# A change to a kernel

A Trainium2 kernel in raw Bass. Each change is traced through the code before it is run; then its result is given, and at the end why.

## The inputs

From the reference program:

~~~python
D_MODEL = 1024
BATCH = 1
SEQ = 512
DEPTH = 1
DEC_BATCH = 8
DEC_SEQ = 8
PAST_LEN = 4096
PAGE_SIZE = 128
GLA_HEADS = 4
GLA_DK = (D_MODEL // 2) // GLA_HEADS
GLA_DV = D_MODEL // GLA_HEADS
GLA_GATE_RANK = 16
GLA_TAU = 16.0
HGRN_EXPAND = 128
HGRN_HEADS = D_MODEL // HGRN_EXPAND
HGRN_DV = D_MODEL // HGRN_HEADS
LB_FLOOR = 1e-20
D_FF = ((8 * D_MODEL // 3 + 255) // 256) * 256
CHUNK = 64
EPS = 1e-6
SPLIT_SIZES = (
    GLA_HEADS * GLA_DK,
    GLA_HEADS * GLA_DK,
    GLA_HEADS * GLA_DV,
    GLA_HEADS * GLA_DV,
    GLA_GATE_RANK,
    HGRN_HEADS * HGRN_EXPAND,
    HGRN_HEADS * HGRN_EXPAND,
    HGRN_HEADS * HGRN_DV,
    HGRN_HEADS * HGRN_DV,
    D_MODEL,
    D_MODEL,
)
D_IN = sum(SPLIT_SIZES)
kernel_name = "gla_hgrn2_parallel_decoder_step"
_drawn_inputs = setup_inputs
def setup_inputs(seed: int = 0) -> dict:
    key = jax.random.key(seed)
    ks = jax.random.split(key, 16)
    f32 = jnp.float32
    nrm = lambda k, s, sc: jax.random.normal(k, s, f32) * sc
    gain = lambda k, s: 1.0 + 0.05 * jax.random.normal(k, s, f32)
    return {
        "x_prompt": nrm(ks[0], (BATCH, SEQ, D_MODEL), 1.0),
        "x_sample": nrm(ks[1], (DEC_BATCH, DEC_SEQ, D_MODEL), 1.0),
        "state_gla": nrm(ks[2], (DEPTH, DEC_BATCH, GLA_HEADS, GLA_DK, GLA_DV), 0.5),
        "state_hgrn": nrm(ks[3], (DEPTH, DEC_BATCH, HGRN_HEADS, HGRN_EXPAND, HGRN_DV), 0.5),
        "norm_mix_pre": gain(ks[4], (DEPTH, D_MODEL)),
        "norm_mix_post": gain(ks[5], (DEPTH, D_MODEL)),
        "norm_ffn_pre": gain(ks[6], (DEPTH, D_MODEL)),
        "norm_ffn_post": gain(ks[7], (DEPTH, D_MODEL)),
        "w_in": nrm(ks[8], (DEPTH, D_MODEL, D_IN), D_MODEL ** -0.5),
        "gla_w_lr2": nrm(ks[9], (DEPTH, GLA_GATE_RANK, GLA_HEADS * GLA_DK), GLA_GATE_RANK ** -0.5),
        "gla_b_lr": nrm(ks[10], (DEPTH, GLA_HEADS * GLA_DK), 0.1),
        "gla_onorm": gain(ks[11], (DEPTH, GLA_DV)),
        "hgrn_lb": nrm(ks[12], (DEPTH, HGRN_HEADS * HGRN_EXPAND), 0.5),
        "hgrn_onorm": gain(ks[13], (DEPTH, HGRN_DV)),
        "w_out": nrm(ks[14], (DEPTH, D_MODEL, D_MODEL), D_MODEL ** -0.5),
        "w_ffn_in": nrm(jax.random.fold_in(ks[15], 0), (DEPTH, D_MODEL, 2 * D_FF), D_MODEL ** -0.5),
        "w_ffn_out": nrm(jax.random.fold_in(ks[15], 1), (DEPTH, D_FF, D_MODEL), D_FF ** -0.5),
    }
def setup_inputs(seed=0):
    import zlib
    import numpy as np
    out = dict(_drawn_inputs(seed))
    spreads = {}
    factors = {}
    for name, (base, spread) in spreads.items():
        noise = np.random.default_rng([zlib.crc32(name.encode()), seed]).standard_normal(out[name].shape)
        drawn = base * np.exp(spread * noise) if base else spread * noise
        out[name] = __import__('jax').numpy.asarray(drawn.astype(out[name].dtype))
    for name, factor in factors.items():
        out[name] = (out[name] * factor).astype(out[name].dtype)
    return out
~~~

## The kernel

This version passes the check below. Parts that the changes do not touch are left out, as marked.

~~~python
from contextlib import ExitStack
import concourse.bass as bass
import concourse.mybir as mybir
ALU = mybir.AluOpType
ACT = mybir.ActivationFunctionType
F32 = mybir.dt.float32
F32R = mybir.dt.float32r
I32 = mybir.dt.int32
P = 128
D = 1024
KT = D // P
TP, NB, SL = 512, 8, 8
TS = NB * SL
T = TP + TS
HT = T // 2
C = 128
NC = TP // C
NT = NC + 1
# ... lines 19 to 27 left out
G = GH
ENDS = [0]
for _w in (512, 512, 1024, 1024, GR, 1024, 1024, 1024, 1024, 1024, 1024):
    ENDS.append(ENDS[-1] + _w)
GQ, GK, GV, GG, GLR, HQ, HF, HI, HG, GA, GB = ENDS[:-1]
UNITS = [(HF, 256, 0), (HF, 256, 1), (GK, 128, 0), (GQ, 128, 0), (HQ, 256, 0), (HQ, 256, 1),
         *[("v", q, q) for q in range(4)],
         (GA, 256, 0), (GG, 256, 0), (GA, 256, 1), (GG, 256, 1),
         (GB, 256, 0), (HG, 256, 0), (GB, 256, 1), (HG, 256, 1)]
NU = len(UNITS)
# ... lines 38 to 43 stand in the diff
KPAIRS = FT // 2
ND = 2 * KPAIRS
ORDER = (NC, 0, 1, 2, 3)
OUT_BANK = ((0, 1, 2, 3, 4), (5, 6, 7, 0, 1))
TURN_BANK = (2, 4, 6, 2, 4)
SET = ((6, 7, 2, 3), (0, 1, 4, 5))
F_BANK = {(0, 4): 6, (0, 0): 7, (0, 1): 2, (0, 2): 3, (0, 3): 0, (1, 4): 1, (1, 0): 4, (1, 1): 5, (1, 2): 6, (1, 3): 7}
# ... lines 51 to 56 left out
PRODUCT_NO = {im: r for r, im in enumerate(PAIR_ORDER)}
# ... lines 58 to 77 left out
NRAW, NSPL = 2, 3
# ... lines 79 to 101 left out
def build(nc, x_prompt, x_sample, state_gla, state_hgrn, norm_mix_pre, norm_mix_post, norm_ffn_pre,
# ... lines 103 to 107 left out
    def sem(name):
        return keep.enter_context(nc.semaphore(name))
    x_hi = sb("x_hi", [P, KT, T], F32R)
    x_lo = sb("x_lo", [P, KT, T], F32R)
    w_raw_t = sb("w_raw_t", [P, NRAW, KT, P])
    w_hi_t = sb("w_hi_t", [P, NSPL, KT, P], F32R)
    w_lo_t = sb("w_lo_t", [P, NSPL, KT, P], F32R)
    ident = sb("ident", [P, P])
    eps_c = sb("eps_c", [P, 1])
    one_c = sb("one_c", [P, 1])
    gain = sb("gain", [P, 2, KT])
    stat = sb("stat", [P, 2, NT])
    h_t = sb("h_t", [P, NT, D])
    ps = keep.enter_context(nc.psum_tensor("ps", [P, 8, 512], F32))
    def proj(u):
        return ps[:, 2 * (u % 2):2 * (u % 2) + 2, 0:HT]
    def out_bank(half, c):
        return ps[:, OUT_BANK[half][c], :]
    def slot(j, name):
        first = 4 + 2 * PLACE[j, name][0]
        return ps[:, first:first + 2, :].rearrange("p a b -> p (a b)")
# ... lines 129 to 132 left out
    w_lo = sem("w_lo")
    low_s = sem("low_s")
    unit_done = sem("unit_done")
    unit_free = sem("unit_free")
    step_done = sem("step_done")
    step_free = [sem("step_free0"), sem("step_free1")]
    small = sem("small")
    consts = sem("consts")
# ... lines 141 to 147 stand in the diff
    turned = sem("turned")
    x_hi_s = sem("x_hi_s")
    x_lo_s = sem("x_lo_s")
    lb_a = sem("lb_a")
    lb_d = sem("lb_d")
    st_in = sem("st_in")
    st_out = sem("st_out")
# ... lines 155 to 180 left out
    win_v, wout_v, wf1_v, wf2_v = v2(w_in), v2(w_out), v2(w_ffn_in), v2(w_ffn_out)
# ... lines 182 to 185 left out
    tok = lambda c: P if c < NC else TS
# ... lines 187 to 189 left out
    def load_unit(eng, u, src, nk=KT):
        eng.dma_start(w_raw_t[:, u % NRAW, 0:nk, :], src).then_inc(w_raw[u % NRAW], 16)
    def rows(t):
        return t.rearrange("p k n -> p (k n)").rearrange("p (a n) -> p a n", a=2)
    def load_out(eng, u):
        half, kp = divmod(u - UB, KT // 2)
        eng.dma_start(rows(w_raw_t[:, u % NRAW, :, :]),
                      wout_v[:, 2 * kp:2 * kp + 2, half * HALF:(half + 1) * HALF]).then_inc(w_raw[u % NRAW], 16)
    def load_values(eng, u, j, q):
        out = rows(w_raw_t[:, u % NRAW, :, :])
        for i, col in enumerate((GV, HI)):
            eng.dma_start(out[:, :, i * DVG:(i + 1) * DVG],
                          win_v[:, 2 * q:2 * q + 2, col + j * DVG:col + (j + 1) * DVG]).then_inc(w_raw[u % NRAW], 16)
# ... lines 203 to 206 left out
    def split_hi(u, nk=KT):
        nc.scalar.activation(w_hi_t[:, u % NSPL, 0:nk, :], w_raw_t[:, u % NRAW, 0:nk, :],
                             ACT.Copy).then_inc(w_hi, 1)
    def split_lo(u, nk=KT):
        nc.vector.tensor_tensor(w_lo_t[:, u % NSPL, 0:nk, :], w_raw_t[:, u % NRAW, 0:nk, :],
                                w_hi_t[:, u % NSPL, 0:nk, :].bitcast(F32), ALU.subtract).then_inc(w_lo, 1)
    def unit_passes(u, out, hi, lo, nk=KT, first=True, last=True, ready=None):
        todo = [(w, x, k) for k in range(nk) for w, x in ((w_lo_t, hi), (w_hi_t, lo), (w_hi_t, hi))]
        for i, (w, x, k) in enumerate(todo):
# ... lines 216 to 221 left out
    xh = lambda k, q: x_hi[:, k, q * HT:(q + 1) * HT]
    xl = lambda k, q: x_lo[:, k, q * HT:(q + 1) * HT]
    merged = sb("merged", [P, KT, T])
    sa = ExitStack()
    A = lambda name, shape, dt=F32: sb(name, shape, dt, sa)
    Am = A("Am", [P, NC * 3, C])
    As = A("As", [P, 3, TS])
    Q = A("Q", [P, 3, T])
    O = A("O", [P, 4, T])
# ... lines 231 to 248 left out
    ones = A("ones", [P, P])
# ... lines 250 to 255 left out
    x_both = A("x_both", [P, KT, P], F32R)
    k_flat = k_t[:, :, :].rearrange("p a b -> p (a b)")
    kblk = [t[:, :, :].rearrange("p a b -> p (a b)")[:, 0:NB * P].rearrange("p (b d) -> p b d", b=NB) for t in (T3, B)]
    over, at = {1: Z[:, :, :]}, 0
    for L in (2, 4, 8, 16, 32, 64, 128):
        blocks = (T if L <= SL else TP) // L
        over[L] = B[:, :, :].rearrange("p a b -> p (a b)")[:, at:at + 3 * blocks].rearrange("p (h n) -> p h n", h=3)
# ... lines 263 to 276 stand in the diff
    def sqo(j, d):
        return E2[:, d, :] if d < 2 else norm_rows(j)[d - 2]
    def rs(j, h):
        return norm_rows(j)[(2, 0, 1)[h]]
    def rs_two(j):
        return Q[:, 0:2, :] if j == G - 1 else k_flat[:, 0:2 * T].rearrange("p (a t) -> p a t", a=2)
    def in_parts(j):
# ... lines 284 to 290 left out
    def out_w(u, hi):
        if u - UB in (3, 4, 5, 7):
            return (xe_hi if hi else xe_lo)[:, {3: 0, 4: 1, 5: 2, 7: 0}[u - UB], 0:D].rearrange("p (a n) -> p a n", a=2)
        slot = (UB + 1 if u == UB + 6 else u) % NSPL
        return rows((w_hi_t if hi else w_lo_t)[:, slot, :, :])
    def out_hi(act, u):
        act.wait_ge(w_raw[u % NRAW], loaded(u))
        act.activation(out_w(u, True), rows(w_raw_t[:, u % NRAW, :, :]), ACT.Copy).then_inc(w_hi, 1)
    def out_lo(dve, u):
        dve.wait_ge(w_hi, u + 1)
        dve.tensor_tensor(out_w(u, False), rows(w_raw_t[:, u % NRAW, :, :]), out_w(u, True).bitcast(F32), ALU.subtract).then_inc(w_lo, 1)
    def out_part(pe, u, c, kk, first, last):
        half, kp = divmod(u - UB, KT // 2)
        k = 2 * kp + kk
        cols = slice(c * P, (c + 1) * P) if c < NC else slice(T - P, T)
        hi, lo = out_w(u, True), out_w(u, False)
        for i, (x, w) in enumerate(((x_hi, lo), (x_lo, hi), (x_hi, hi))):
# ... lines 308 to 313 left out
    def ss_rows(i, b):
        first = TS * (i % 2) + 32 * (b // 4)
        return slice(first, first + 32)
# ... lines 317 to 328 left out
    fa = work[:, 0:2 * T].rearrange("p (a n) -> p a n", a=2)
    fu = work[:, 2 * T:4 * T].rearrange("p (a n) -> p a n", a=2)
    fs = work[:, 4 * T:5 * T]
    part = sb("part", [P, 2, NT])
    blocks = ExitStack()
    block = blocks.enter_context(nc.Block())
    @block.sync
# ... lines 336 to 344 stand in the diff
            sp.dma_start(t, v).then_inc(small, 16)
        for j in range(G):
            for n, (col, width, t) in enumerate(UNITS):
                if j == 0 and n == 0:
                    continue
                u = j * NU + n + 1
                sp.wait_ge(w_lo, u)
                if col == "v":
                    load_values(sp, u, j, t)
                else:
                    first = j * width + col + t * P
                    load_unit(sp, u, win_v[:, :, first:first + P])
        for u in range(UB, UB + 5):
            sp.wait_ge(w_lo, u)
            load_out(sp, u)
    @block.gpsimd
    def _(pool):
        n = 0
        for t in (ident, ones, mask, rowm):
            ins = nc.gpsimd.memset(t[:], 0.0 if t is ident else 1.0)
            ins.then_inc(consts, 1)
            n += 1
        pool.wait_ge(consts, n)
        nc.gpsimd.affine_select(out=ident[:], in_=ident[:], compare_op=ALU.not_equal, fill=1.0, base=0,
                                pattern=[[-1, P]], channel_multiplier=1).then_inc(consts, 1)
        n += 1
        nc.gpsimd.tensor_copy(ones_r[:, :], ones[:, :]).then_inc(consts, 1)
        n += 1
        pool.wait_ge(w_raw[0], loaded(0))
        nc.gpsimd.tensor_copy(w_hi_t[:, 0, :, :], w_raw_t[:, 0, :, :]).then_inc(w_hi, 1)
        pool.wait_ge(w_hi, 1)
        nc.gpsimd.tensor_tensor(w_hi_t[:, 0, :, GR:2 * GR], w_raw_t[:, 0, :, 0:GR], w_hi_t[:, 0, :, 0:GR].bitcast(F32),
                                ALU.subtract).then_inc(low_s, 1)
        pool.wait_ge(low_s, 1)
        nc.gpsimd.tensor_copy(w_hi_t[:, 0, :, 2 * GR:4 * GR], w_hi_t[:, 0, :, 0:2 * GR].bitcast(F32)).then_inc(w_lo, 2)
        pool.wait_ge(w_raw[1], loaded(1))
        nc.gpsimd.tensor_copy(w_hi_t[:, 1, :, :], w_raw_t[:, 1, :, :]).then_inc(w_hi, 1)
        pool.wait_ge(w_hi, 2)
        nc.gpsimd.tensor_tensor(w_lo_t[:, 1, :, :], w_raw_t[:, 1, :, :], w_hi_t[:, 1, :, :].bitcast(F32), ALU.subtract).then_inc(w_lo, 1)
        pool.wait_ge(consts, n)
        for i, L in enumerate(LEVELS):
            m = mask[:, i, :].rearrange("p (a r) -> p a r", r=L)
            nc.gpsimd.affine_select(out=m, in_=m, compare_op=ALU.is_ge, fill=0.0, base=0,
                                    pattern=[[-2 * L, C // 2 // L], [0, L]], channel_multiplier=1).then_inc(consts, 1)
            n += 1
            pool.wait_ge(consts, n)
            nc.gpsimd.affine_select(out=m, in_=m, compare_op=ALU.is_ge, fill=0.0, base=L - 1,
                                    pattern=[[2 * L, C // 2 // L], [0, L]], channel_multiplier=-1).then_inc(consts, 1)
            n += 1
        nc.gpsimd.affine_select(out=rowm[:], in_=rowm[:], compare_op=ALU.is_ge, fill=0.0, base=0,
                                pattern=[[-SL, 2 * NB]], channel_multiplier=1).then_inc(consts, 1)
        n += 1
        pool.wait_ge(consts, n)
        nc.gpsimd.affine_select(out=rowm[:], in_=rowm[:], compare_op=ALU.is_ge, fill=0.0, base=SL - 1,
                                pattern=[[SL, 2 * NB]], channel_multiplier=-1).then_inc(consts, 1)
        n += 1
        pool.wait_ge(consts, n)
        nc.gpsimd.tensor_tensor(rowm[:, 0:NB], rowm[:, 0:NB], rowm[:, NB:2 * NB], ALU.add).then_inc(consts, 1)
        n += 1
        for t in (Am[:], As[:]):
            nc.gpsimd.memset(t, 0.0).then_inc(consts, 1)
            n += 1
        assert n == CONSTS, n
        pool.wait_ge(turned, NT)
# ... lines 409 to 412 left out
        def store_states(j):
# ... lines 414 to 421 left out
            if in_parts(j):
                pool.wait_ge(sq_hi, j + 1)
                for h in (1, 2):
                    nc.gpsimd.tensor_tensor(square_part(j, h, False), norm_rows(j)[h - 1], square_part(j, h, True).bitcast(F32),
                                            ALU.subtract).then_inc(sq_lo, 1)
# ... lines 427 to 429 left out
        def add_squares(j):
            pool.wait_ge(o_sq, j * 4 + 2)
            nc.gpsimd.tensor_tensor(E2[:, 0, :], E2[:, 0, :], E2[:, 1, :], ALU.add).then_inc(sq_sum, 1)
            if in_parts(j):
                pool.wait_ge(sq_sum, summed(j) - 2)
                nc.gpsimd.tensor_copy(square_part(j, 0, True), E2[:, 0, :]).then_inc(sq_sum, 1)
                pool.wait_ge(sq_sum, summed(j) - 1)
# ... lines 437 to 445 stand in the diff
            pool.wait_ge(st_out, j * 80 + 80)
            load_states(j + 1)
        store_states(G - 1)
    @block.scalar
# ... lines 450 to 468 stand in the diff
        split_hi(2)
        act.wait_ge(lb_d, 1)
        act.activation(lb[:, 1, :], lb[:, 1, :], ACT.Exp).then_inc(lb_a, 1)
        act.wait_ge(lb_d, 2)
        act.activation(lb[:, 5, :], lb[:, 5, :], ACT.Ln, scale=-1.0, bias=one_c[:, :]).then_inc(lb_a, 1)
        act.wait_ge(unit_done, 1)
        act.activation(halves(glr[:, :]), glr_out[0:4 * GR], ACT.Copy).then_inc(unit_free, 1)
# ... lines 476 to 480 left out
        def evacuate(j, n):
            src = proj(j * NU + n + 1)
            act.wait_ge(unit_done, j * NU + n + 2)
            if n < 2:
                act.activation(halves(Z[:, 1 + n, :]), src, ACT.Copy).then_inc(unit_free, 1)
            elif n == 2:
                act.activation(halves(K[:, 0, :]), src, ACT.Copy).then_inc(unit_free, 1)
            elif n < 6:
                act.activation(halves(Q[:, n - 3, :]), src, ACT.Copy,
                               scale=float(P) ** -0.5 if n == 3 else 1.0).then_inc(unit_free, 1)
            elif n % 2 == 0:
                act.wait_ge(gate_s, j * 4 + (n - GATE0) // 2 + 1)
                act.activation(halves(E2[:, 0, :]), src, ACT.Sigmoid).then_inc(unit_free, 1)
            else:
                act.activation(halves(E2[:, 1, :]), src, ACT.Sigmoid)
                act.activation(halves(Gt[:, (n - GATE0) // 2, :]), src, ACT.Copy).then_inc(unit_free, 1)
                act.drain().then_inc(gate_in, 1)
        def spread(h):
            for b in range(NB):
                ins = act.activation(kblk[h][:, b, :], k_t[:, NC, h * P:(h + 1) * P], ACT.Copy, scale=rowm[:, b:b + 1])
            ins.then_inc(kblk_s, 1)
        def values(j, i):
# ... lines 503 to 505 left out
            else:
                act.wait_ge(unit_done, j * NU + GATE0 + 1)
            if c < NC:
                ins = act.activation(v_t[:, c, :], ps[:, V_BANK[c], :], ACT.Copy)
# ... lines 510 to 513 left out
            else:
                act.activation(v_swap_t[0:TS, :], ps[TS:P, V_BANK[c], :], ACT.Copy)
                act.activation(v_swap_t[TS:P, :], ps[0:TS, V_BANK[c], :], ACT.Copy).then_inc(v_swap, 1)
        def output(j, d):
            freed(act.activation(O[:, d, :], step(j, f"o{d}")[:, 0:T], ACT.Copy), j, f"o{d}")
        def squares(j, d0):
            act.drain()
            for d in (d0, d0 + 1):
                act.activation(sqo(j, d), O[:, d, :], ACT.Square)
                act.drain().then_inc(o_sq, 1)
            if d0 == 2 and in_parts(j):
                for h in (1, 2):
                    ins = act.activation(square_part(j, h, True), norm_rows(j)[h - 1], ACT.Copy)
                ins.then_inc(sq_hi, 1)
        def norm(j, heads):
            for h in heads:
                s = step(j, f"norm{h}")
                freed(act.activation(halves(rs(j, h)), s.rearrange("p (a b) -> p a b", a=2)[:, :, 0:HT], ACT.Ln, scale=1.0 / (DVG if h == 0 else P), bias=eps_c[:, :]), j, f"norm{h}")
            act.drain()
            for h in heads:
                act.activation(rs(j, h), rs(j, h), ACT.Exp, scale=-0.5).then_inc(rst, 1)
        def decays(j):
            s = step(j, "decay")
            freed(act.activation(halves(Z[:, 0, :]), s.rearrange("p (a b) -> p a b", a=2)[:, :, 0:HT],
                                 ACT.Identity, bias=blr4[:, j:j + 1]), j, "decay")
# ... lines 539 to 541 left out
            act.activation(T3[:, :, :], T3[:, :, :], ACT.Exp, scale=-1.0)
            act.drain()
            act.activation(T3[:, :, :], T3[:, :, :], ACT.Ln, bias=one_c[:, :]).then_inc(z_abs, 1)
        def early_hi(k):
            act.activation(x_hi[:, k, :], merged[:, k, :], ACT.Copy).then_inc(m_hi, 1)
        def keys(j):
            act.wait_ge(l_dve, j + 1)
            act.activation(Z[:, 0, :], B[:, 0, :], ACT.Exp, scale=1.0 / TAU)
# ... lines 550 to 561 left out
        for j, n in SLOTS[:G * NU]:
            if j < G:
                u = j * NU + n + 3
                act.wait_ge(w_raw[u % NRAW], loaded(u))
                act.wait_ge(unit_done, u - 2)
# ... lines 567 to 580 left out
            if j < G:
# ... lines 582 to 591 left out
                if n == 15:
                    turn_k(j)
                    if j == 0:
                        act.wait_ge(consts, CONSTS)
# ... lines 596 to 633 left out
        for k in range(KT - 2, KT):
            act.wait_ge(merged_s, G + 1 + k - (KT - 2))
            early_hi(k)
    @block.vector
    def _(dve):
        dve.memset(eps_c[:, :], EPS)
        dve.memset(one_c[:, :], 1.0)
        dve.memset(stat[:, :, :], 1.0).then_inc(setup, 1)
        dve.drain().then_inc(unit_free, 1)
        dve.drain().then_inc(step_free[0], 1)
# ... lines 644 to 664 stand in the diff
        dve.tensor_tensor(lb[:, 1, :], gain[:, 1, :], gain[:, 1, :], ALU.subtract).then_inc(lb_d, 1)
        dve.wait_ge(lb_a, 1)
        dve.reciprocal(lb[:, 2, :], lb[:, 1, :])
        dve.drain()
        dve.tensor_tensor(lb[:, 1, :], lb[:, 1, :], lb[:, 2, :], ALU.mult)
        dve.drain()
        dve.tensor_tensor(lb[:, 3, :], lb[:, 1, :], lb[:, 1, :], ALU.subtract)
# ... lines 672 to 685 left out
        def log_decays(j):
            dve.wait_ge(z_abs, j + 1)
            dve.scalar_tensor_tensor(B[:, :, :], Z[:, :, :], 0.0, T3[:, :, :], ALU.min, ALU.subtract)
# ... lines 689 to 691 left out
            dve.tensor_tensor(K[:, 1:3, :], B[:, 1:3, :], Z[:, 1:3, :], ALU.subtract).then_inc(l_dve, 1)
        def block_decays(j):
# ... lines 694 to 697 left out
            for L in LEVELS:
                n = over[2 * L].shape[2]
                two = over[L][:, :, 0:2 * n].rearrange("p h (n b) -> p h n b", b=2)
                dve.tensor_tensor(over[2 * L].rearrange("p h (n o) -> p h n o", o=1), two[:, :, :, 0:1], two[:, :, :, 1:2], ALU.mult)
# ... lines 702 to 704 left out
        def level_next(j, i):
# ... lines 706 to 719 left out
            dve.tensor_tensor(qf, qf, first.broadcast_to(shape), ALU.mult)
            ins = dve.tensor_tensor(kf, kf, behind.broadcast_to(shape), ALU.mult)
            ins.then_inc(lvl if i < NL - 1 else qs, 1)
        def level_take(j, i):
# ... lines 724 to 736 left out
            ins = dve.copy_predicated(
                Am[:, :, :].rearrange("p h (a b) -> p h a b", b=2 * L)[:, :, :, L:2 * L],
                m.broadcast_to([P, 3 * NC, n, L]),
                s[:, 0:3 * NC * C // 2].rearrange("p (h a r) -> p h a r", a=n, r=L))
            if L <= 4:
                n = TS // 2 // L
# ... lines 743 to 758 left out
        def gate(j, t):
# ... lines 760 to 762 left out
            dve.scalar_tensor_tensor(Gt[:, t, :], Gt[:, t, :], onm[:, min(t, 2):min(t, 2) + 1], E2[:, 0, :],
                                     ALU.mult, ALU.mult).then_inc(gate_s, 1)
# ... lines 765 to 782 left out
        def sample_states(j, i):
# ... lines 784 to 786 left out
            for b, o in state_places(i):
                st = ssg[:, b, :] if h == 0 else ssh[:, b, h - 1, :]
                ins = dve.scalar_tensor_tensor(st, st, dec[:, h, NC + b:NC + b + 1],
                                               s[:, o:o + w], ALU.mult, ALU.add)
            freed(ins, j, f"ss{i}")
            dve.drain().then_inc(ss_s, 1)
        def early_lo(k):
            dve.wait_ge(m_hi, k + 1)
            dve.tensor_tensor(x_lo[:, k, :], merged[:, k, :], x_hi[:, k, :].bitcast(F32), ALU.subtract).then_inc(m_lo, 1)
        def gated(j, d):
            dve.wait_ge(o_sq, j * 4 + d + 2)
            dve.tensor_tensor(O[:, d:d + 2, :], O[:, d:d + 2, :], Gt[:, d:d + 2, :], ALU.mult)
            dve.drain()
        for j, n in SLOTS:
            if j < G:
# ... lines 802 to 805 left out
                if n == GATE0:
                    dve.wait_ge(v_swap, j + 1)
                    freed(dve.tensor_tensor(v_t[:, NC, :], ps[:, V_BANK[NC], :], v_swap_t, ALU.add), j, "v")
# ... lines 809 to 812 left out
                if n == 7:
                    if j == 0:
                        dve.wait_ge(consts, CONSTS)
                    diagonal(j)
                    dve.tensor_tensor(Q[:, :, :], Q[:, :, :], Z[:, :, :], ALU.mult).then_inc(lvl, 1)
# ... lines 818 to 825 left out
            if 0 < j < G:
# ... lines 827 to 835 left out
                if n == 4:
                    dve.wait_ge(rst, (j - 1) * 3 + 2)
                    dve.tensor_tensor(O[:, 2:4, :], O[:, 2:4, :], rs_two(j - 1), ALU.mult)
                if n == 5:
                    dve.wait_ge(rst, (j - 1) * 3 + 3)
                    dve.tensor_tensor(O[:, 0:2, :], O[:, 0:2, :], rs(j - 1, 0).rearrange("p (o t) -> p o t", o=1).broadcast_to([P, 2, T]), ALU.mult)
                    dve.drain()
                    dve.tensor_tensor(merged[:, 2 * j - 2:2 * j, :], O[:, 0:2, :], O[:, 2:4, :], ALU.add).then_inc(merged_s, 1)
# ... lines 844 to 846 left out
        for k in range(2, KT - 2):
# ... lines 848 to 859 left out
        dve.tensor_tensor(O[:, 2:4, :], O[:, 2:4, :], rs_two(G - 1), ALU.mult)
        dve.wait_ge(rst, (G - 1) * 3 + 3)
        for i in range(2):
            dve.tensor_tensor(O[:, i, :], O[:, i, :], rs(G - 1, 0), ALU.mult)
            if i == 1:
                early_lo(KT - 2)
            dve.drain()
            dve.tensor_tensor(merged[:, KT - 2 + i, :], O[:, i, :], O[:, 2 + i, :], ALU.add).then_inc(merged_s, 1)
# ... lines 868 to 896 stand in the diff
            pe.wait_ge(step_free[where], uses + 1)
            if name == "decay":
                for q in range(2):
                    m = nc.tensor.matmul(s[:, q * 512:q * 512 + HT], wlr4[2 * GR * q:2 * GR * (q + 1), j * P:(j + 1) * P],
                                         glr[2 * GR * q:2 * GR * (q + 1), q * HT:(q + 1) * HT], start=True, stop=True)
            elif name == "diag":
                pe.wait_ge(qk_in, j + 1)
                for a in range(3 * NT):
                    c, h = divmod(a, 3)
                    for t in range(0, tok(c), STRIP):
                        cols = slice(c * C + t, c * C + t + STRIP)
                        m = nc.tensor.matmul(s[t:t + STRIP, a * STRIP:(a + 1) * STRIP], K[:, h, cols], Q[:, h, cols], start=True, stop=True)
            elif name[:5] == "level":
# ... lines 910 to 925 left out
                if L <= 4:
                    for h in range(3):
                        o = 3 * NC * C // 2 + h * TS // 2
                        for t in range(0, TS, STRIP):
                            m = nc.tensor.matmul(s[t:t + STRIP, o + t // 2:o + (t + STRIP) // 2], K[:, h, TP + t:TP + t + STRIP],
                                                 second(Q[:, h, TP + t:TP + t + STRIP], L), start=True, stop=True)
            elif name[:2] == "kt":
# ... lines 933 to 935 left out
                for a in (range(8) if i == 0 else range(8, 3 * NT)):
                    c, h = divmod(a, 3)
                    m = nc.tensor.transpose(s[0:tok(c), (a % 8) * P:(a % 8 + 1) * P], K[:, h, c * P:c * P + tok(c)], ident[:, :])
            elif name[:2] == "ds":
                i = int(name[2:])
                pe.wait_ge(k_tok, j + 1)
                for c in (2 * i, 2 * i + 1):
                    for h, (a, b) in enumerate(((0, 256), (256, 384), (384, 512))):
                        o = (c % 2) * 512
                        m = nc.tensor.matmul(s[:, o + a:o + b], k_t[:, c, h * P:(h + 1) * P], v_t[:, c, a:b], start=True, stop=True)
            elif name[0] == "o":
                d = int(name[1:])
                h = head_of[d]
                cols = slice(d * P, (d + 1) * P)
# ... lines 950 to 966 left out
            elif name[:4] == "norm":
# ... lines 968 to 970 left out
                elif in_parts(j):
# ... lines 972 to 975 left out
                if j == 0 and h == 0:
                    pe.wait_ge(consts, CONSTS)
                for q in range(2):
                    half = slice(q * HT, (q + 1) * HT)
                    if in_parts(j):
                        for hi in (False, True):
                            m = nc.tensor.matmul(s[:, q * 512:q * 512 + HT], ones_r[:, :], square_part(j, h, hi)[:, half], start=not hi, stop=hi)
                    else:
                        m = nc.tensor.matmul(s[:, q * 512:q * 512 + HT], ones[:, :], sqo(j, (0, 2, 3)[h])[:, half], start=True, stop=True)
            elif name in ("ss0", "ss2"):
# ... lines 986 to 996 left out
            elif name in ("ss1", "ss3"):
                return
            m.then_inc(step_done, 1)
        def value_unit(j, q):
            u = j * NU + V0 + q + 1
            pe.wait_ge(w_lo, u + 2)
# ... lines 1003 to 1005 left out
            hi, lo = (rows(t[:, u % NSPL, :, :]) for t in (w_hi_t, w_lo_t))
            for i, c in enumerate(V_ORDER):
# ... lines 1008 to 1013 left out
                for kk in range(2):
                    k = 2 * q + kk
                    if c < NC:
                        todo += [(x_hi[:, k, tokens(c)], lo[:, kk, :]), (x_lo[:, k, tokens(c)], hi[:, kk, :]), (x_hi[:, k, tokens(c)], hi[:, kk, :])]
                    else:
                        todo += [(x_both[:, k, :], lo[:, kk, :]), (x_both[:, k, :], hi[:, kk, :])]
                for t, (x, w) in enumerate(todo):
                    m = nc.tensor.matmul(ps[:, V_BANK[c], :], x, w, start=q == 0 and t == 0, stop=q == 3 and t == len(todo) - 1)
                if q == 3 and i < NT - 1:
                    m.then_inc(v_done, 1)
            m.then_inc(unit_done, 1)
# ... lines 1025 to 1036 stand in the diff
                for c in range(NC):
                    for kk in range(2):
                        out_part(nc.tensor, UB + n, c, kk, n == 0 and kk == 0, kk == 1)
            for h, name in slot_steps(j, n):
                do_step(h, name)
    a32_flat = a32[:, :, :].rearrange("p k n -> p (k n)")
    merged_flat = merged[:, :, :].rearrange("p k n -> p (k n)")
    def place(row, n, first=0):
        return a32_flat[:, row * T + first:row * T + first + n]
    g_post = place(0, D)
    g_pre = place(2, D)
    hn = place(4, 3 * D).rearrange("p (s d) -> p s d", s=3)
    msq = place(10, D)
    mt = a32[:, FT - KT:FT, :]
    quarter = lambda ap: ap.rearrange("p (k n) -> p k n", k=KT // 2)
    sums = {"s1": quarter(place(4, 2 * T, 2 * D)), "s2": quarter(place(12, 2 * T)), "s3": quarter(place(0, 2 * T)),
            "s4": quarter(place(2, 2 * T))}
    x_raw = {"a11": mt[:, 0:4, 0:HT], "a12": mt[:, 4:8, 0:HT], "a21": mt[:, 0:4, HT:T], "a22": mt[:, 4:8, HT:T]}
    def operand(name, hi):
        at = X_PLACE[name]
        if at < 4:
            return (x_hi if hi else x_lo)[:, 2 * at:2 * at + 2, :].rearrange("p a n -> p (a n)").rearrange("p (k n) -> p k n", k=4)
        return quarter((xe_hi if hi else xe_lo)[:, at - 4, :])
    raw_even = merged_flat[:, 0:2 * D].rearrange("p (u k n) -> p u k n", u=2, k=KT)
    w_sums = merged_flat[:, 2 * D:4 * D].rearrange("p (s k n) -> p s k n", s=4, k=4)
    def raw_pair(i):
        return w_raw_t[:, :, :, :] if i % 2 == 1 else raw_even
    def ring(slot, hi):
        if slot < NSPL:
            return (w_hi_t if hi else w_lo_t)[:, slot, :, :]
        return (w2_hi if hi else w2_lo)[:, 0:KT, :]
    def group(i, g, hi):
        if g == "g1":
            return (w2_hi if hi else w2_lo)[:, KT:KT + 4, :]
# ... lines 1071 to 1080 left out
    def bank(i, m):
        return ps[:, SET[i % 2][BANK[m]], 0:HT]
# ... lines 1083 to 1086 left out
        before = mine[mine.index((i, g)) - 1]
# ... lines 1088 to 1093 left out
    m_half0 = work[:, 0:NT * HALF].rearrange("p (t n) -> p t n", t=NT)
# ... lines 1095 to 1166 left out
    def _(sp):
        def load_pair(i, u, first):
            sp.dma_start(raw_pair(i)[:, u, :, :], wf1_v[:, :, first:first + P]).then_inc(pair_raw[i % 2], 16)
        def load_rows(n):
            half, kp = divmod(n, KPAIRS)
            sp.dma_start(rows(w_raw_t[:, n % NRAW, :, :]),
                         wf2_v[:, 2 * kp:2 * kp + 2, half * HALF:(half + 1) * HALF]).then_inc(d_raw[n % NRAW], 16)
        sp.wait_ge(m_lo, KT // 2)
        load_pair(0, 0, 0)
        load_pair(0, 1, FF)
        for u in range(UB + 5, UC):
            sp.wait_ge(w_lo, u)
            load_out(sp, u)
            if u == UB + 5:
                sp.wait_ge(step_done, NO[G - 1, "o3"] + 1)
                sp.dma_start(g_post, norm_mix_post.partition_broadcast(P).rearrange("p o d -> p (o d)")).then_inc(g_post_in, 16)
        sp.wait_ge(st_out, 80 * G)
        for c in range(NT):
            sp.dma_start(h_t[0:tok(c), c, :], xp_v[c] if c < NC else xs_v).then_inc(h_in[c], 16)
        sp.wait_ge(merged_s, G + 2)
        sp.dma_start(g_pre, norm_ffn_pre.partition_broadcast(P).rearrange("p o d -> p (o d)")).then_inc(g_pre_in, 16)
        sp.wait_ge(w_lo, UC)
        load_pair(1, 1, FF + P)
        sp.wait_ge(w_lo, UC + 1)
# ... lines 1191 to 1196 left out
        sp.dma_start(g_last, norm_ffn_post.partition_broadcast(P).rearrange("p o d -> p (o d)")).then_inc(g_in, 16)
# ... lines 1198 to 1200 left out
        for n in range(2, ND):
            sp.wait_ge(d_lo, n - 1)
            load_rows(n)
        for i, t in enumerate(ORDER):
            n = tok(t)
            out = yp_v[t] if t < NC else ys_v
            sp.wait_ge(y_front, i + 1)
            sp.dma_start(out[:, 0:HALF], f_half[0:n, t, :]).then_inc(y_out, 16)
            sp.wait_ge(y_back, i + 1)
            sp.dma_start(out[:, HALF:D], f_back[t][0:n, :]).then_inc(y_out, 16)
        sp.wait_ge(y_out, 2 * 16 * NT)
    @block.gpsimd
    def _(pool):
        for i, g in FIRST:
            if (i, g) == (0, "g0"):
                pool.wait_ge(unit_done, UB + 3)
# ... lines 1217 to 1223 left out
    def _(act):
        act.wait_ge(unit_done, UB + 2)
# ... lines 1226 to 1228 left out
        def out_square(half, c):
            n = tok(c)
            act.wait_ge(out_done, NT * half + c + 1)
            act.activation(msq[0:n, 0:HALF], out_bank(half, c)[P - n:P, :], ACT.Square, accum_out=part[0:n, half, c:c + 1]).then_inc(m_sq, 1)
            act.drain()
        def root(c, src, bias, done):
# ... lines 1235 to 1237 left out
            act.activation(stat[0:n, 1, c:c + 1], stat[0:n, 1, c:c + 1], ACT.Exp, scale=-0.5).then_inc(done, 1)
# ... lines 1239 to 1249 left out
        def x_copy(c):
            act.wait_ge(h_turn, c + 1)
            act.activation(mt[:, :, c * P:c * P + tok(c)], turned_tile(c), ACT.Copy).then_inc(x_tok, 1)
        def first_x_hi(x):
            act.drain()
            act.activation(operand(x, True), x_raw[x], ACT.Copy).then_inc(a_hi, 1)
        def front(i):
# ... lines 1257 to 1259 left out
            act.activation(fa[:, i % 2, HT:T], bank(i, "m1"), ACT.Copy).then_inc(m1_s, 1)
        def corner(i):
            act.wait_ge(product, PRODUCT_NO[i, "m2"] + 1)
            act.activation(fa[:, i % 2, 0:HT], bank(i, "m2"), ACT.Copy).then_inc(c11_s, 1)
        def sum_hi(k, x):
            act.wait_ge(s_rest, k)
            act.activation(operand(x, True), sums[x], ACT.Copy).then_inc(xs_hi, 1)
        def group_hi(i, g):
# ... lines 1268 to 1272 left out
            act.activation(group(i, g, True), group_raw(i, g), ACT.Copy).then_inc(g_hi, 1)
# ... lines 1274 to 1302 left out
        act.activation(operand("s2", True)[:, :, 0:XM], sums["s2"][:, :, 0:XM], ACT.Copy).then_inc(s_hi, 1)
# ... lines 1304 to 1306 left out
        act.activation(operand("s2", True)[:, :, XM:HT], sums["s2"][:, :, XM:HT], ACT.Copy).then_inc(xs_hi, 1)
        sum_hi(1, "s1")
        sum_hi(2, "s3")
        act.activation(operand("a22", True), x_raw["a22"], ACT.Copy).then_inc(xs_hi, 1)
# ... lines 1311 to 1327 left out
        def rows_hi(n):
# ... lines 1329 to 1333 left out
            act.activation(d_ring(n, True), w_raw_t[:, n % NRAW, :, :], ACT.Copy).then_inc(d_hi, 1)
        def act_hi(n):
# ... lines 1336 to 1339 left out
            for kk in range(2):
# ... lines 1341 to 1343 left out
                act.activation(act_tile(n, kk)[:, 0:T], a32[:, k, :], ACT.Copy).then_inc(k_hi, 1)
# ... lines 1345 to 1356 left out
        def squares(half):
            for i, t in enumerate(ORDER):
# ... lines 1359 to 1364 left out
                else:
                    act.wait_ge(f_done, 4 * half + 1)
                    act.activation(f_two[0:TS, 1, :], src[TS:2 * TS, :], ACT.Copy).then_inc(s_lo, 1)
                    act.wait_ge(s_sum, half + 1)
                    src = f_half[:, t, :] if half == 0 else f_two[:, 0, :]
                act.activation(junk[half][0:n, t, :], src[0:n, :], ACT.Square, accum_out=part[0:n, half, t:t + 1]).then_inc(sq_s, 1)
# ... lines 1371 to 1373 left out
                else:
                    act.activation(stat[0:n, 1, t:t + 1], part[0:n, 1, t:t + 1], ACT.Ln, scale=1.0 / D, bias=stat[0:n, 0, t:t + 1])
                    act.drain()
                    act.activation(stat[0:n, 1, t:t + 1], stat[0:n, 1, t:t + 1], ACT.Exp, scale=-0.5).then_inc(y_rms, 1)
# ... lines 1378 to 1385 left out
    def _(dve):
        def group_lo(i, g):
# ... lines 1388 to 1391 left out
            dve.tensor_tensor(group(i, g, False), group_raw(i, g), group(i, g, True).bitcast(F32),
                              ALU.subtract).then_inc(first_lo if (i, g) in FIRST else g_lo, 1)
        def weight_sums(i, parts=(0, 1, 2)):
            q = raw_pair(i).rearrange("p u (s k) n -> p (u s) k n", s=2)
            if 0 in parts:
                dve.wait_ge(pair_raw[i % 2], 32 * (i // 2 + 1))
                dve.tensor_tensor(w_sums[:, 0:2, :, :], q[:, 2:4, :, :], q[:, 0:3:2, :, :], ALU.subtract).then_inc(t_s, 1)
                dve.drain()
            if 1 in parts:
                dve.tensor_tensor(w_sums[:, 2, :, :], q[:, 3, :, :], w_sums[:, 0, :, :], ALU.subtract).then_inc(t_s, 1)
                dve.drain()
                dve.tensor_tensor(w_sums[:, 3, :, :], q[:, 1, :, :], w_sums[:, 2, :, :], ALU.subtract).then_inc(t_s, 1)
        def operand_lo(x):
            src = x_raw[x] if x in x_raw else sums[x]
            dve.tensor_tensor(operand(x, False), src, operand(x, True).bitcast(F32), ALU.subtract).then_inc(xs_lo, 1)
# ... lines 1407 to 1411 left out
        def half_gain(half, c, out, done):
            n = tok(c)
            dve.wait_ge(m_sq, NT * half + c + 1)
            dve.tensor_tensor(out, out_bank(half, c)[P - n:P, :], g_post[P - n:P, half * HALF:(half + 1) * HALF], ALU.mult).then_inc(done, 1)
        def normed(c):
            n = tok(c)
            dve.wait_ge(h_rms, c + 1)
            dve.scalar_tensor_tensor(hn[0:n, c % 3, :], h_t[0:n, c, :], stat[0:n, 1, c:c + 1], g_pre[0:n, :],
                                     ALU.mult, ALU.mult).then_inc(hn_s, 1)
# ... lines 1421 to 1429 left out
        def new_h(c):
# ... lines 1431 to 1439 left out
            dve.scalar_tensor_tensor(h_t[0:n, c, HALF:D], back, stat[0:n, 1, c:c + 1], h_t[0:n, c, HALF:D],
                                     ALU.mult, ALU.add).then_inc(h_s, 1)
# ... lines 1442 to 1468 left out
        x_sum("s2", sums["s1"], ALU.subtract, x_raw["a11"], main).then_inc(s_main, 1)
# ... lines 1470 to 1475 left out
        x_sum("s2", sums["s1"], ALU.subtract, x_raw["a11"], rest).then_inc(s_rest, 1)
        dve.wait_ge(xs_hi, 1)
        s2_lo(rest).then_inc(xs_lo, 1)
        x_sum("s3", x_raw["a11"], ALU.subtract, x_raw["a21"], whole).then_inc(s_rest, 1)
# ... lines 1480 to 1483 left out
        dve.tensor_tensor(sums["s4"], x_raw["a12"], sums["s2"], ALU.subtract).then_inc(s_rest, 1)
# ... lines 1485 to 1487 left out
        def gated(i):
            dve.wait_ge(sig_s, i + 1)
            dve.drain()
            dve.tensor_tensor(a32[:, i, :], fs, fu[:, i % 2, :], ALU.mult).then_inc(act_s, 1)
        def upper_sum(i):
            dve.wait_ge(m1_s, i + 1)
            add_up(i, "m6", fu[:, i % 2, 0:HT], fa[:, i % 2, HT:T]).then_inc(u2_s, 1)
        def lower_sum(i):
            dve.drain()
            add_up(i, "m7", fu[:, i % 2, HT:T], fu[:, i % 2, 0:HT]).then_inc(v_s, 1)
        def lower_right(i):
            dve.drain()
            add_up(i, "m5", fu[:, i % 2, HT:T], fu[:, i % 2, HT:T]).then_inc(c22_s, 1)
        def lower_left(i):
            add_up(i, "m4", fa[:, i % 2, HT:T], fu[:, i % 2, 0:HT]).then_inc(c21_s, 1)
        def upper_right(i):
            dve.drain()
            add_up(i, "m3", fu[:, i % 2, 0:HT], fu[:, i % 2, 0:HT]).then_inc(c12_s, 1)
        def rows_lo(n):
            dve.wait_ge(d_hi, n + 1)
            dve.tensor_tensor(d_ring(n, False), w_raw_t[:, n % NRAW, :, :], d_ring(n, True).bitcast(F32), ALU.subtract).then_inc(d_lo, 1)
        def act_lo(n):
            for kk in range(2):
                k, t = 2 * (n % KPAIRS) + kk, act_tile(n, kk)
                dve.wait_ge(k_hi, 2 * n + kk + 1)
                dve.tensor_tensor(t[:, T + TS:2 * T], a32[:, k, 0:TP], t[:, 0:TP].bitcast(F32), ALU.subtract).then_inc(k_lo, 1)
                dve.tensor_tensor(t[:, T:T + TS], a32[:, k, TP:T], t[:, TP:T].bitcast(F32), ALU.subtract).then_inc(k_lo, 1)
# ... lines 1515 to 1556 left out
        def first_half():
            for i, t in enumerate(ORDER):
                n = tok(t)
                if t == NC:
# ... lines 1561 to 1563 left out
                    dve.tensor_tensor(f_half[0:n, t, :], f_half[0:n, t, :], g_last[0:n, 0:HALF], ALU.mult).then_inc(f_free, 1)
                else:
                    dve.wait_ge(sq_s, i + 1)
                    dve.tensor_tensor(f_half[:, t, :], f_bank(0, t), g_last[:, 0:HALF], ALU.mult).then_inc(f_free, 1)
        def second_half():
            for i, t in enumerate(ORDER):
# ... lines 1570 to 1577 left out
                dve.scalar_tensor_tensor(f_half[0:n, t, :], f_half[0:n, t, :], stat[0:n, 1, t:t + 1], h_t[0:n, t, 0:HALF],
                                         ALU.mult, ALU.add).then_inc(y_front, 1)
                dve.drain()
                dve.scalar_tensor_tensor(f_back[t][0:n, :], f_back[t][0:n, :], stat[0:n, 1, t:t + 1], h_t[0:n, t, HALF:D],
                                         ALU.mult, ALU.add).then_inc(y_back, 1)
# ... lines 1583 to 1591 left out
    def _(pe):
# ... lines 1593 to 1601 left out
        for kp in range(3):
            for kk in range(2):
                ins = out_part(nc.tensor, UB + kp, NC, kk, kp == 0 and kk == 0, kk == 1)
            ins.then_inc(unit_done, 1)
        for u in (UB + 4, UB + 5):
            pe.wait_ge(w_lo, u + 2)
            for kk in range(2):
                out_part(nc.tensor, u, 0, kk, u == UB + 4 and kk == 0, kk == 1)
        pe.wait_ge(w_lo, UB + 5)
        for kk in range(2):
            pe.wait_ge(m_lo, KT - 1 + kk)
# ... lines 1613 to 1617 left out
        pe.wait_ge(w_lo, UB + 8)
# ... lines 1619 to 1621 left out
        pe.wait_ge(w_lo, UB + 9)
# ... lines 1623 to 1734 left out
~~~

## The check

Each version is built for the chip and then run in the instruction-level simulator with its race detector on. The run must end, and the outputs must be finite and agree with the reference within bounds. A version can fail by a data race, a semaphore race, a deadlock, NaN or inf, wrong values, a read of memory that it has not written, or a refusal by the build. The simulator fills memory that was never written with NaN and refuses most reads of bytes that still belong to an earlier tile.

## Change 1, to the kernel above

~~~diff
--- before.py
+++ after.py
@@ -38,6 +38,10 @@
 V0, GATE0 = 6, 10
 V_ORDER = (0, 1, 4, 2, 3)
 V_BANK = {0: 2, 1: 3, 4: 4, 2: 0, 3: 1}
+X_BANK = (0, 4, 2, 0, 6)
+X_PARTS = ((0, 0, P), (1, 0, P), (2, 0, HT - 2 * P), (2, HT - 2 * P, P), (3, 0, P), (4, 0, TS))
+NX = len(X_PARTS)
+FIRST_X = 3
 UB = 1 + G * NU
 UC = UB + D // P
 HALF = D // 2
@@ -141,7 +145,7 @@
     setup = sem("setup")
     x_in = [sem(f"x_in{c}") for c in range(NT)]
     gain_in = sem("gain_in")
-    gain_diag = sem("gain_diag")
+    sum_1 = sem("sum_1")
     gain_row = sem("gain_row")
     squared = sem("squared")
     scaled = sem("scaled")
@@ -263,14 +267,19 @@
         at += 3 * blocks
     assert at <= 3 * T
     xt = [h_t[:, c, :] for c in range(NT)]
-    gains = O[:, :, :].rearrange("p a b -> p (a b)")[:, 0:D].rearrange("p (k n) -> p k n", k=KT)
     gain_rows = ps[:, 6:8, :].rearrange("p a b -> p (a b)")
     glr_out = ps[:, 4:6, 0:HT]
     def turned_x(c):
-        return ps[:, 2 * (c % 3):2 * (c % 3) + 2, :].rearrange("p a b -> p (a b)").rearrange("p (k t) -> p k t", k=KT)[:, :, 0:tok(c)]
+        bank = X_BANK[c]
+        if c == NC:
+            return ps[:, bank, :].rearrange("p (k t) -> p k t", k=KT)
+        return ps[:, bank:bank + 2, :].rearrange("p a b -> p (a b)").rearrange("p (k t) -> p k t", k=KT)
     def tokens(c):
         return slice(c * P, c * P + tok(c))
     v_swap_t = h_t[:, NC, 0:4 * P]
+    x_cols = lambda i: slice(X_PARTS[i][0] * P + X_PARTS[i][1], X_PARTS[i][0] * P + X_PARTS[i][2])
+    x_turned = lambda i: turned_x(X_PARTS[i][0])[:, :, X_PARTS[i][1]:X_PARTS[i][2]]
+    square_1 = O[:, :, :].rearrange("p a b -> p (a b)")[:, 0:D]
     square = v_t[:, :, :].rearrange("p a b -> p (a b)")[:, 0:D]
     def norm_rows(j):
         return [Q[:, i, :] for i in range(3)] if j == G - 1 else [k_flat[:, i * T:(i + 1) * T] for i in range(3)]
@@ -336,9 +345,10 @@
     def _(sp):
         sp.dma_start(gain[:, 0, :], norm_mix_pre).then_inc(gain_in, 16)
         for c in range(NT):
+            if c == 3:
+                load_unit(sp, 0, win_v[:, :, GLR:GLR + P])
+                load_unit(sp, 1, win_v[:, :, UNITS[0][0]:UNITS[0][0] + P])
             sp.dma_start(xt[c][0:tok(c), :], xp_v[c] if c < NC else xs_v).then_inc(x_in[c], 16)
-        load_unit(sp, 0, win_v[:, :, GLR:GLR + P])
-        load_unit(sp, 1, win_v[:, :, UNITS[0][0]:UNITS[0][0] + P])
         for t, v in ((gain[:, 1, :], hgrn_lb),
                      (onm[:, 0:2], gla_onorm), (onm[:, 2:3], hgrn_onorm), (blr4[:, :], gla_b_lr),
                      *((wlr4[i * GR:(i + 1) * GR, :], gla_w_lr2.rearrange("o r d -> (o r) d")) for i in range(4))):
@@ -437,9 +447,9 @@
                 nc.gpsimd.tensor_tensor(square_part(j, 0, False), E2[:, 0, :], square_part(j, 0, True).bitcast(F32),
                                         ALU.subtract).then_inc(sq_sum, 1)
         load_states(0)
-        pool.wait_ge(x_hi_s, NT)
+        pool.wait_ge(x_hi_s, NX)
         nc.gpsimd.tensor_copy(x_both[:, :, 0:TS], x_hi[:, :, TP:T].bitcast(F32)).then_inc(both_s, 1)
-        pool.wait_ge(x_lo_s, NT)
+        pool.wait_ge(x_lo_s, NX)
         nc.gpsimd.tensor_copy(x_both[:, :, TS:P], x_lo[:, :, TP:T].bitcast(F32)).then_inc(both_s, 1)
         for j in range(G - 1):
             store_states(j)
@@ -450,19 +460,35 @@
     def _(act):
         act.preload_act_table_set("natural_log_exp_and_others")
         act.wait_ge(setup, SETUP)
-        for i in range(NT + 2):
-            if i < NT:
-                n = tok(i)
-                act.wait_ge(x_in[i], 16)
-                act.activation(square[0:n, :], xt[i][0:n, :], ACT.Square, accum_out=stat[0:n, 0, i:i + 1])
-                act.drain()
-                act.activation(stat[0:n, 1, i:i + 1], stat[0:n, 0, i:i + 1], ACT.Ln, scale=1.0 / D, bias=eps_c[0:n, :])
-                act.drain()
-                act.activation(stat[0:n, 1, i:i + 1], stat[0:n, 1, i:i + 1], ACT.Exp, scale=-0.5).then_inc(squared, 1)
-            if i >= 2:
-                c = i - 2
-                act.wait_ge(turned, c + 1)
-                act.activation(x_hi[:, :, tokens(c)], turned_x(c), ACT.Copy).then_inc(x_hi_s, 1)
+        def square_sum(c):
+            n = tok(c)
+            act.wait_ge(x_in[c], 16)
+            act.activation(square[0:n, :], xt[c][0:n, :], ACT.Square, accum_out=stat[0:n, 0, c:c + 1])
+        def inverse_root(c0, c1):
+            n = tok(c0)
+            act.drain()
+            act.activation(stat[0:n, 1, c0:c1], stat[0:n, 0, c0:c1], ACT.Ln, scale=1.0 / D, bias=eps_c[0:n, :])
+            act.drain()
+            act.activation(stat[0:n, 1, c0:c1], stat[0:n, 1, c0:c1], ACT.Exp, scale=-0.5).then_inc(squared, c1 - c0)
+        def main_part(i):
+            act.wait_ge(turned, X_PARTS[i][0] + 1)
+            act.activation(x_hi[:, :, x_cols(i)], x_turned(i), ACT.Copy).then_inc(x_hi_s, 1)
+        square_sum(0)
+        inverse_root(0, 1)
+        square_sum(2)
+        act.wait_ge(sum_1, 1)
+        inverse_root(1, 3)
+        main_part(0)
+        square_sum(3)
+        inverse_root(3, 4)
+        main_part(1)
+        main_part(2)
+        square_sum(NC)
+        inverse_root(NC, NT)
+        act.wait_ge(x_lo_s, FIRST_X)
+        main_part(3)
+        main_part(4)
+        main_part(5)
         act.wait_ge(small, 16 * 8)
         act.wait_ge(w_raw[2 % NRAW], loaded(2))
         act.wait_ge(w_lo, 3)
@@ -644,21 +670,29 @@
         dve.drain().then_inc(step_free[1], 1)
         dve.drain().then_inc(gate_s, 1)
         dve.drain().then_inc(merged_s, 1)
-        dve.wait_ge(consts, 5)
-        dve.wait_ge(gain_in, 16)
-        dve.tensor_tensor(gains, ident[:, :].rearrange("p (o n) -> p o n", o=1).broadcast_to([P, KT, P]),
-                          gain[:, 0, :].rearrange("p (k o) -> p k o", o=1).broadcast_to([P, KT, P]), ALU.mult).then_inc(gain_diag, 1)
+        def scale_x(c):
+            n = tok(c)
+            dve.wait_ge(squared, c + 1)
+            dve.scalar_tensor_tensor(xt[c][0:n, :], xt[c][0:n, :], stat[0:n, 1, c:c + 1], gain_rows[0:n, :],
+                                     ALU.mult, ALU.mult).then_inc(scaled, 1)
+        def rest_part(i):
+            dve.wait_ge(x_hi_s, i + 1)
+            dve.tensor_tensor(x_lo[:, :, x_cols(i)], x_turned(i), x_hi[:, :, x_cols(i)].bitcast(F32), ALU.subtract).then_inc(x_lo_s, 1)
+        dve.wait_ge(x_in[1], 16)
+        dve.drain()
+        dve.scalar_tensor_tensor(square_1, xt[1], 1.0, xt[1], ALU.mult, ALU.mult, accum_out=stat[:, 0, 1:2]).then_inc(sum_1, 1)
         dve.wait_ge(gain_row, 1)
-        for i in range(NT + 2):
-            if i < NT:
-                n = tok(i)
-                dve.wait_ge(squared, i + 1)
-                dve.scalar_tensor_tensor(xt[i][0:n, :], xt[i][0:n, :], stat[0:n, 1, i:i + 1], gain_rows[0:n, :],
-                                         ALU.mult, ALU.mult).then_inc(scaled, 1)
-            if i >= 2:
-                c = i - 2
-                dve.wait_ge(x_hi_s, c + 1)
-                dve.tensor_tensor(x_lo[:, :, tokens(c)], turned_x(c), x_hi[:, :, tokens(c)].bitcast(F32), ALU.subtract).then_inc(x_lo_s, 1)
+        scale_x(0)
+        scale_x(1)
+        scale_x(2)
+        rest_part(0)
+        rest_part(1)
+        rest_part(2)
+        scale_x(3)
+        scale_x(NC)
+        rest_part(3)
+        rest_part(4)
+        rest_part(5)
         dve.wait_ge(small, 16 * 8)
         dve.wait_ge(w_hi, 3)
         split_lo(2)
@@ -868,29 +902,45 @@
         early_lo(KT - 1)
     @block.tensor
     def _(pe):
-        pe.wait_ge(gain_diag, 1)
+        pe.wait_ge(gain_in, 16)
         pe.wait_ge(consts, 5)
-        for k in range(2):
-            m = nc.tensor.matmul(gain_rows[:, k * HALF:(k + 1) * HALF], ones[:, :], gains[:, 4 * k:4 * k + 4, :], start=True, stop=True)
+        for k in range(KT):
+            m = nc.tensor.transpose(gain_rows[:, k * P:(k + 1) * P], gain[:, 0, k:k + 1].broadcast_to([P, P]), ident[:, :])
         m.then_inc(gain_row, 1)
-        for c in range(NT):
+        def turn_x(c):
             n = tok(c)
-            if c >= 3:
-                pe.wait_ge(x_lo_s, c - 2)
-                for _ in range(4):
-                    nc.tensor.matmul(ps[:, 3 * (c - 3), 0:P], ones[:, :], ones[:, :], start=True, stop=True)
             pe.wait_ge(scaled, c + 1)
             for k in range(KT):
                 m = nc.tensor.transpose(turned_x(c)[:, k, :], xt[c][0:n, k * P:(k + 1) * P], ident[0:n, 0:n])
             m.then_inc(turned, 1)
-        pe.wait_ge(w_lo, 2)
-        for q in range(2):
-            pe.wait_ge(x_lo_s, 3 if q == 0 else NT)
+        def low_rank(q):
             for k in range(KT):
                 for x in (x_lo, x_hi):
                     m = nc.tensor.matmul(glr_out[:, q, :], w_hi_t[:, 0, k, :], x[:, k, q * HT:(q + 1) * HT],
                                          start=k == 0 and x is x_lo, stop=k == KT - 1 and x is x_hi)
-        m.then_inc(unit_done, 1)
+            return m
+        def first_unit(q):
+            for k in range(KT):
+                for n, (w, x) in enumerate(((w_lo_t, xh), (w_hi_t, xl), (w_hi_t, xh))):
+                    m = nc.tensor.matmul(proj(1)[:, q, :], w[:, 1, k, :], x(k, q), start=k == 0 and n == 0, stop=k == KT - 1 and n == 2)
+            return m
+        turn_x(0)
+        turn_x(1)
+        turn_x(2)
+        pe.wait_ge(x_lo_s, 1)
+        for _ in range(4):
+            nc.tensor.matmul(ps[:, 0, 0:P], ones[:, :], ones[:, :], start=True, stop=True)
+        pe.wait_ge(w_lo, 2)
+        pe.wait_ge(x_lo_s, FIRST_X)
+        low_rank(0)
+        turn_x(3)
+        turn_x(NC)
+        pe.wait_ge(x_lo_s, FIRST_X + 1)
+        pe.wait_ge(w_lo, 3)
+        first_unit(0)
+        pe.wait_ge(x_lo_s, NX)
+        low_rank(1).then_inc(unit_done, 1)
+        first_unit(1).then_inc(unit_done, 1)
         def do_step(j, name):
             s = slot(j, name)
             where, uses = PLACE[j, name]
@@ -1025,12 +1075,12 @@
         for j, n in SLOTS:
             if j < G and V0 <= n < GATE0:
                 value_unit(j, n - V0)
-            elif j < G:
+            elif 0 < j < G or j == 0 and n > 0:
                 u = j * NU + n + 1
                 pe.wait_ge(unit_free, u)
                 pe.wait_ge(w_lo, u + 2)
                 unit_passes(u, proj(u), xh, xl).then_inc(unit_done, 1)
-            elif n < 3:
+            elif j == G and n < 3:
                 pe.wait_ge(unit_free, UB)
                 pe.wait_ge(m_lo, 2 * n + 2)
                 pe.wait_ge(w_lo, UB + n + 2)
~~~

### Trace

**1. The hunks, in order.**
- Constants: `X_BANK`, `X_PARTS`, `NX` = 6, `FIRST_X` = 3. Known sizes: P 128, KT 8, TP 512, TS 64, T 576, HT 288, NT 5.
- Semaphore `gain_diag` becomes `sum_1`.
- Views: `gains` in `O` goes. `turned_x` uses banks 0-1, 4-5, 2-3, 0-1, and 6 alone. `x_cols`, `x_turned` and `square_1` (first 1024 columns of `O`) are new.
- SP: weight units 0 and 1 load before tile 3 of x.
- Pool: waits on `x_hi_s` and `x_lo_s` go from NT to NX.
- ACT: loop unrolled; tile 1's sum of squares leaves it.
- DVE: gains product removed; sum of squares of tile 1 added; scale and low parts reordered.
- PE: gain rows by transposes; low rank and unit 1 split by token half.
- PE slot loop: unit 1 (j = 0, n = 0) skipped; last branch restricted to `j == G`.

**2. Part coverage.** `x_cols` gives 0:128, 128:256, 256:288 (HT - 2P = 32), 288:384, 384:512, 512:576. All 576 columns are covered once, and parts 0-2 are exactly the first half. Tile 4's view is 512/8 = 64 columns per k, which matches `tok(NC)` = 64 and fills bank 6 only.

**3. Gain rows.** `nc.tensor.transpose(gain_rows[:, k*P:(k+1)*P], gain[:, 0, k:k+1].broadcast_to([P, P]), ident)` gives out[i, j] = gain[j, 0, k] for every i. The old product, ones against diag(gain), gave the same matrix. Input and output are both F32 and each output is 512 bytes within one bank. Is a step of 0 legal for the operand? The Trainium skill describes an operand as start plus step/count pairs, with only dim 0 bound to step one row; the free step of 0 fits that form, though no line states it for transposes. PE waits `gain_in` 16 and `consts` 5, which cover `gain` and `ident`. DVE's dropped waits on those two protected only the removed product; its printed mask work waits `consts, CONSTS`, and `gain[:, 1, :]` comes under `small`.

**4. Sum of squares of tile 1.** DVE waits `x_in[1]` 16, drains (closing the memset of `stat`), then writes `square_1` and `stat[:, 0, 1:2]`, incrementing `sum_1`. Both inputs are the same SBUF tile, so they share a start quadrant. ACT never reads `xt[1]`, so nothing lost its `x_in[1]` wait. ACT runs `square_sum(2)`, waits `sum_1`, then `inverse_root(1, 3)` drains and reads both sums. That `accum_out` on this op adds is what the call intends; the Trainium skill does not say which operation it uses for this instruction. `O` is next written by ACT's `output`, after ACT has waited `sum_1`.

**5. Values of `squared`.** The increments give 1, then 3 (by 2), 4, 5. `scale_x(c)` waits c+1: 1, 2, 3, 4, 5. Does `scale_x(1)` pass at 2 too early? The value jumps 1 to 3, with both columns written by one Exp, so it cannot. In-place writes to `xt[c]` follow ACT's read: tile 2's square precedes 3, tile 3's precedes 4, tile 4's precedes 5. Tile 1 is read by DVE itself, which increments `sum_1`; ACT waits `sum_1` before the Exp that takes `squared` to 3, and `scale_x(1)` overwrites the tile only after that.

**6. `square` in v_t.** Uses 0, 2, 3, 4 on ACT each have the drain of `inverse_root` before the next. The stat write, Ln and Exp are separated by drains as well.

**7. PSUM banks, ACT against DVE.**
- `main_part(1)` (4-5) may run beside `rest_part(0)` (0-1).
- `main_part(2)` (2-3) may run beside `rest_part(1)` (4-5), or `rest_part(0)`.
- `main_part(3)` reads 2-3, and so does `rest_part(2)`: a read against a read in one bank raises `PSUM_COLLISION` by the Trainium skill's PSUM page. The line `act.wait_ge(x_lo_s, FIRST_X)` puts part 3 after `rest_part(2)`.
- `main_part(4)` (0-1) may meet `rest_part(3)` (2-3); `main_part(5)` (6) may meet `rest_part(4)` (0-1) or `rest_part(3)`.
- `scale_x(3)` and `scale_x(NC)` read 6-7. `main_part(5)` needs `turned` 5, hence `scaled` 5, so both are over.

**8. PSUM banks, PE against readers.**
- Dummy matmuls in bank 0 wait `x_lo_s` 1: tile 0 has been read by both engines. `turn_x(3)` overwrites 0-1 behind them in PE order.
- `low_rank(0)` writes bank 4 after `x_lo_s` 3; tile 1 is finished at 2.
- `turn_x(NC)` writes bank 6 after `scaled` 5, the last reader of gain rows.
- `first_unit(0)` writes bank 2 after `x_lo_s` 4, when parts 2 and 3 of tile 2 are read.
- `low_rank(1)` writes bank 5 and `first_unit(1)` bank 3, after 6.
- Unit 2 writes 0-1; PE has already seen `x_lo_s` 6, so tile 3 is done. Steps in banks 6-7 also come later than that.

**9. Operands of the split matmuls.** `low_rank(0)` and `first_unit(0)` read columns 0:288, parts 0-2, after 3 and 4. Weights: slot 0 under `w_lo` 2, unit 1's slot 1 under `w_lo` 3. Unit 1's pass order, starts and stops match `unit_passes` as called before; each bank has one group, opened and closed in turn.

**10. Counts of `unit_done` and `unit_free`.** `low_rank(1)` makes 1, `first_unit(1)` makes 2. ACT's low-rank copy waits 1; PE completes in order, so half 0 is complete too. `evacuate(0, 0)` waits 2 and reads `proj(1)`. The skipped u = 1 wait was only `unit_free` 1, DVE's initial drain. Unit 2 still waits 2, reached only after both that drain and the low-rank copy. Weight slot 0 is reused by unit 3 after `unit_done` 1, slot 1 by unit 4 after 2.

**11. Deadlock by hand.** DVE: sum_1, `gain_row`, scale 0. ACT gives squared 1, then 3; DVE scales 1 and 2; PE turns 0, 1, 2. ACT does parts 0, 1, 2 with squared 4 between, then squared 5 before its wait on `x_lo_s` 3. DVE rests 0-2 reach 3, then scales 3 and 4 with squared already in reach. PE, past `w_lo` 2 from Pool, turns 3 and 4. ACT parts 3-5 and DVE rests 3-5 follow. Pool supplies `w_lo` 3 before it waits `turned` NT, so no cycle forms. SP's early loads wait on nothing.

**12. Pool and other waits.** `x_both` copies wait 6, covering part 5. `turned` still ends at 5. Lines 409 to 412 and 1003 to 1005 are not shown. For printed waits, each changed semaphore has a single incrementing engine.

**13. Slot loop.** (0, 0) takes no branch and falls to `slot_steps`; (0, n > 0) and 0 < j < G run as before; j = G keeps the three output units.

**14. Weighing.** No fault was found. The riskiest access is `main_part(3)` on banks 2-3 beside `rest_part(2)`, closed by `act.wait_ge(x_lo_s, FIRST_X)`. What remains open is the builder's view of the step-0 transpose and of `accum_out` on DVE. The forecast is a pass.

Verdict before the run: it passes the check (chance of passing: 87 in 100).

### Result

The version passed the check. It also gave the right result on a Trainium2 chip.

## Why change 1 passed

A near version failed with a data race:

~~~text
PsumBankConflict: PSUM bank conflict (core 0): DVE READ(ps) and the earlier Activation READ(ps) both use PSUM bank 2, partitions 0-31, and nothing orders them: the earlier instruction is Activation instruction #13 and engine DVE is only synchronized with Activation instructions through #12.
Prior Instruction I-404 : ACT Activation wait:S[turned]>=3 out=[dt.float32r@x_hi_set+288:[[4608, 128], [576, 8], [1, 96]]] in=[dt.float32@ps_set+1056:[[4096, 128], [128, 8], [1, 96]], 0, 1, 0] func=ActivationFunctionType.Copy  update:S[x_hi_s]++1
[cut]
~~~

From that version to this one:

~~~diff
--- before.py
+++ after.py
@@ -484,7 +484,8 @@
         main_part(1)
         main_part(2)
-        main_part(3)
         square_sum(NC)
         inverse_root(NC, NT)
+        act.wait_ge(x_lo_s, FIRST_X)
+        main_part(3)
         main_part(4)
         main_part(5)
@@ -689,6 +690,6 @@
         rest_part(2)
         scale_x(3)
+        scale_x(NC)
         rest_part(3)
-        scale_x(NC)
         rest_part(4)
         rest_part(5)
~~~

The easiest place to break is tile 2, which `X_PARTS` cuts at column 288: parts 2 and 3 both lie in banks 2-3. DVE's `rest_part(2)` waits only for `x_hi_s` 3, so ACT may already be in `main_part(3)` in the same banks. The deciding rule is the Trainium skill's PSUM page: no two engines may be in one bank and quadrant at once, reads against reads included. The message applies the same rule.

In this version `act.wait_ge(x_lo_s, FIRST_X)` stands before `main_part(3)`. `x_lo_s` reaches 3 only when `rest_part(2)` completes, so ACT enters the banks after DVE has left. In the other direction, `rest_part(3)` waits for `x_hi_s` 4.

The near version ran `main_part(3)` straight after `main_part(2)`, without that wait. Its message names the ACT side: output at `x_hi_set+288`, 96 columns, input at `ps_set+1056`, which is bank 2 plus 32, under `turned` 3. That is `main_part(3)`. DVE was synchronized through ACT #12, likely `main_part(2)`, and the conflict was with #13. The printed part of the message does not show the DVE instruction, but the code leaves `rest_part(2)`: of the two low parts that read bank 2, `rest_part(3)` waits for `x_hi_s` 4, which `main_part(3)` itself makes.

This version passed the simulator and gave the right result on the chip; the near version on a chip is not run.

The trace in hindsight. Step 7 decided it: it named `main_part(3)` against `rest_part(2)` in banks 2-3, the pair the near version's message points to, and closed it with the `x_lo_s` wait. The `squared` values 1, 3, 4, 5 and the six parts over 576 columns recount correctly. Step 9's match of starts and stops with `unit_passes`, and step 4's next writer of `O`, lean partly on left-out lines. The result settles the two open doubts for this use: the builder took the transpose with a step of 0, and `accum_out` on DVE gave a usable sum, on the chip as well.

To carry over. When a PSUM tile is cut into parts that two engines read in turn, check that the first engine's next part in the same bank and quadrant is ordered, one way or the other, against the second engine's previous part; reads against reads count.
